# A change to a kernel

A Trainium2 kernel in raw Bass. Each change is traced through the code before it is run; then its result is given, and at the end why.

## The inputs

From the reference program:

~~~python
D_MODEL = 1024
BATCH = 1
SEQ = 256
DEPTH = 1
CTX_LEN = 256
GRID_W = 64
N_HEADS = 8
HEAD_DIM = 64
D_ATTN = N_HEADS * 2 * HEAD_DIM
D_HYENA = D_MODEL
SHORT_CONV = 3
FILTER_EMB = 33
FILTER_ORDER = 64
DECAY_TARGET = 1e-2
FAST_DECAY_PCT = 0.3
SLOW_DECAY_PCT = 1.5
D_FF = 2816
ROPE_THETA = 10000.0
Q_BLOCK = 128
N_MOD = 9
N_PROJ = 3 * D_HYENA + 3 * D_ATTN + 2 * D_MODEL
SPLITS = (3 * D_HYENA, 3 * D_HYENA + D_ATTN, 3 * D_HYENA + 2 * D_ATTN, 3 * D_HYENA + 3 * D_ATTN)
EPS = 1e-6
RWKV_HEAD = 64
RWKV_HEADS = 8
RWKV_DIM = RWKV_HEADS * RWKV_HEAD
W_LORA = 64
A_LORA = 64
G_LORA = 128
DECAY_SCALE = math.exp(-0.5)
LNX_EPS = 64e-5
ATT_HEADS = 8
ATT_KV_HEADS = 2
ATT_HEAD = 64
ATT_DIM = ATT_HEADS * ATT_HEAD
KV_DIM = ATT_KV_HEADS * ATT_HEAD
WINDOW = 128
BLOCK = 128
NEG_INF = -1e30
N_EXPERTS = 16
CAPACITY_FACTOR = 2
EXPERT_FF = 1024
NORM_EPS = 1e-6
RWKV_COLS = 3 * RWKV_DIM + G_LORA + 2 * W_LORA + 2 * A_LORA
_drawn_inputs = setup_inputs
def setup_inputs(seed=0):
    out = dict(first_inputs(seed))
    for name, value in second_inputs(seed + 1).items():
        if name != "x":
            out[name + "_2"] = value
    return out
def setup_inputs(seed=0):
    import zlib
    import numpy as np
    out = dict(_drawn_inputs(seed))
    spreads = {}
    factors = {'norm_g': 3.218,
     'hy_conv_b': 47.46,
     'filt_b1': 5.152,
     'filt_b2': 4.894,
     'filt_b3': 3.166,
     'filt_freq': 8.0,
     'lambda_q1': 5.025,
     'lambda_k1': 7.134,
     'subln_g': 92.349,
     'w_up_f_2': 3.54,
     'w_up_b_2': 3.886,
     'k_k_2': 200.0,
     'ln_x_b_2': 7.825,
     'attn_sink_2': 14.864,
     'a_up_f_2': 2.703,
     'a_up_b_2': 2.935,
     'k_a_2': 3.783,
     'ln_x_w_2': 2.955}
    for name, (base, spread) in spreads.items():
        noise = np.random.default_rng([zlib.crc32(name.encode()), seed]).standard_normal(out[name].shape)
        drawn = base * np.exp(spread * noise) if base else spread * noise
        out[name] = jnp.asarray(drawn.astype(out[name].dtype))
    for name, factor in factors.items():
        out[name] = (out[name] * factor).astype(out[name].dtype)
    return out
~~~

## The kernel

This version passes the check below. Parts that the changes do not touch are left out, as marked.

~~~python
import math
import numpy as np
import concourse.bass as bass
from concourse import mybir
from contextlib import ExitStack
P = 128
D = 1024
T = 256
KD = D // P
D_FF = 2816
FT = D_FF // P
N_MOD = 9
HEADS = 8
N_EXP = 16
CAP = 2 * T // N_EXP
FFT = 2 * T
SLAB = 16 * P
RING = 4
EX_RING = 16
GROUP = 4
N_GROUPS = N_EXP // GROUP
LAM_INIT = 0.8 - 0.6 * math.exp(-0.3 * 0)
DECAY_SCALE = math.exp(-0.5)
EPS = 1e-6
LNX_EPS = 64e-5
RW_TILES = [13, 14, 4, 5, 6, 7, 0, 1, 2, 3, 8, 9, 10, 11, 12]
US_K, US_R, US_V, US_G = 2, 6, 10, 14
COLS = [("b_ada", 72), ("g", 48), ("cw0", 24), ("cw1", 24), ("cw2", 24), ("cb", 24), ("hyb", 8), ("subg", 1),
# ... lines 29 to 33 left out
    COL0[_n] = _at
    _at += _c
N_COLS = _at
DENSE = [("ada_head", 8), ("ffn1_in", FT + 28), ("ffn1_out", 11), ("z", 12), ("qk", 8), ("v", 4), ("gates", 8),
         ("hyout", 4), ("daout", 4), ("wo", 4), ("ffn2_in", FT), ("ffn2_out", 11), ("rwkv", 18.5 + 8)]
N_DENSE = int(math.ceil(sum(n for _, n in DENSE)))
def _rot(n, banks=(0, 1, 2, 3)):
    return {b: len(range(i, n, len(banks))) for i, b in enumerate(banks)}
STAGES = [("mlp", {5: 3}), ("lam", {7: 1}), ("w4", _rot(8)), ("knorm", {5: 1}), ("kdft", _rot(10)),
          ("ada_head", {7: 2, 6: 2}), ("ffn1_in", {0: 11, 1: 11, 2: 11, 3: 11, 7: 7, 6: 7}), ("ffn1_out", _rot(8)),
          ("z", _rot(24)), ("qk", {**_rot(16), 5: 8, 6: 8}), ("ut", {5: 2, 6: 2}), ("v", _rot(16)),
          ("uspec", {0: 2, 1: 2, 2: 2, 3: 2}), ("yinv", _rot(8)), ("gates", _rot(16)),
          ("att", {0: 8, 1: 8, 2: 8, 3: 8, 5: 8, 6: 8, 7: 8}), ("onorm", {5: 1, 0: 1, 1: 1, 2: 1, 3: 1}),
          ("hyout", _rot(8)), ("daout", _rot(8)), ("wo", _rot(8)),
# ... lines 48 to 56 left out
FILLS = {}
# ... lines 58 to 62 left out
def constants():
# ... lines 64 to 71 left out
    decay = np.exp(-t * np.abs(deltas)).astype(f32)
# ... lines 73 to 83 left out
    fwd = np.concatenate([re, im, alt], axis=1)
    bwd = np.concatenate([re, -im, alt], axis=1)
    bwd[0] = 0.0
    fk = np.concatenate([fwd, bwd], axis=0)
    out["FK"] = fk.reshape(4, P, 5 * P).transpose(1, 0, 2).reshape(P, 20 * P).astype(f32)
    inv = np.concatenate([2 * re.T, 2 * im.T], axis=0) / FFT
    inv[0] = 1.0 / FFT
    inv[T] = last / FFT
# ... lines 92 to 114 left out
    for half in range(2):
        for par in range(2):
# ... lines 117 to 134 left out
N_SMALL = 4 * P + 1 + 64 + CAP + 4
N_MASKS = 2 * 4 * P + 14 * P + 2 * T
def blocks(w):
    k, n = w.shape
    return w.reshape(k // P, P, n // P, P).transpose(2, 0, 1, 3)
def slabs(b):
    b = b.reshape(-1, P, P)
    pad = -len(b) % 16
    if pad:
        b = np.concatenate([b, np.zeros((pad, P, P), b.dtype)])
    return b.reshape(-1, 16, P, P).transpose(0, 2, 1, 3).reshape(-1, P, SLAB)
def wide(w, n=256):
    return w.reshape(KD, P, -1, n).transpose(2, 1, 0, 3).reshape(-1, P, KD * n)
def k_pairs(w):
    return w.reshape(KD // 2, 2, P, D).transpose(0, 2, 1, 3).reshape(KD // 2, P, SLAB)
def cols(v):
    return v.reshape(-1, P).T
def pad_rows(v):
    return np.concatenate([v, np.zeros((P - v.shape[0], v.shape[1]), v.dtype)], axis=0)
def lay_out(inp):
    g = {k: np.asarray(v) for k, v in inp.items()}
    ada = np.stack([k_pairs(g["w_ada"][0][:, m * D:m * D + D]) for m in range(N_MOD)])
    def ffn_in(w):
        b = blocks(w)
        return np.stack([b[:FT], b[FT:]], axis=1)
    f1 = ffn_in(g["w_ff_in"][0, 0])
    mixed = []
    for i in range(5):
        mixed += [ada[2 + i], slabs(f1[4 * i:4 * i + 4])]
    mixed += [ada[7], ada[8], slabs(f1[20:22])]
    w_in = g["w_in"][0]
    w2 = g["w_in_2"][0]
    b2 = blocks(w2)
    order = [h for j in range(4) for h in (j, 4 + j)]
    qcols = np.concatenate([np.arange(1920 + 64 * h, 1920 + 64 * h + 64) for h in order])
# ... lines 170 to 173 left out
        blocks(g["w_proj_rwkv_2"][0]).reshape(-1, P, P), blocks(g["w_proj_attn_2"][0][arows]).reshape(-1, P, P),
        blocks(g["w_out_2"][0]).reshape(-1, P, P)])
    dense = np.concatenate([
        ada[0], ada[1], *mixed, slabs(blocks(g["w_ff_out"][0, 0])), slabs(blocks(w_in[:, :5 * D])),
        wide(w_in[:, 5 * D:6 * D]), slabs(blocks(w_in[:, 6 * D:])), slabs(blocks(g["w_hy_out"][0])),
        slabs(blocks(g["w_da_out"][0])), slabs(blocks(g["w_o"][0])), slabs(ffn_in(g["w_ff_in"][0, 1])),
        slabs(blocks(g["w_ff_out"][0, 1])), slabs(second)])
    assert dense.shape == (N_DENSE, P, SLAB), dense.shape
    gate, up, down = (np.stack([k_pairs(w) for w in g[n][0]]).reshape(N_GROUPS, GROUP, KD // 2, P, SLAB).swapaxes(1, 2)
                      for n in ("exp_w_gate_2", "exp_w_up_2", "exp_w_down_2"))
    gate_up = np.stack([gate, up], axis=2).reshape(N_GROUPS, -1, P, SLAB)
    experts = np.concatenate([gate_up, down.reshape(N_GROUPS, -1, P, SLAB)], axis=1).reshape(-1, P, SLAB)
    xT = g["x"][0].T.reshape(KD, P, T)
    cT = g["ctx"][0].T.reshape(KD, P, T)
    tokens = np.concatenate([xT, cT], axis=2).transpose(1, 0, 2).reshape(P, KD * 2 * T)
    cond = np.stack([cols(g["c"][0]), cols(g["c_ctx"])], axis=2).reshape(P, KD * 2)
    def mu(v):
        return v.reshape(15, P)[RW_TILES].T
# ... lines 192 to 207 left out
    filt = np.concatenate([w1, g["filt_w2"][0], g["filt_w3"][0]], axis=1)
    lora = np.concatenate([
        np.concatenate([g["w_up_f_2"][0], g["w_up_b_2"][0]], axis=0),
        np.concatenate([g["a_up_f_2"][0], g["a_up_b_2"][0]], axis=0), g["g_up_2"][0]], axis=1)
    router = g["w_router_2"][0].reshape(KD, P, N_EXP).transpose(1, 0, 2).reshape(P, KD * N_EXP)
    out = {"dense": dense, "experts": experts, "tokens": tokens, "cond": cond, "cols": cc, "filt": filt,
           "w4": g["filt_w4"][0], "lora": lora, "router": router}
    out.update(constants())
    return {k: np.ascontiguousarray(v) for k, v in out.items()}
_ARRAYS = ["dense", "experts", "tokens", "cond", "cols", "filt", "w4", "lora", "router", "zT", "decay", "Fu", "FK",
           "Finv", "rope", "small", "headbc", "masks"]
def build(nc, dram, out_dram):
    fp32 = mybir.dt.float32
    ALU = mybir.AluOpType
    ACT = mybir.ActivationFunctionType
    AXX = mybir.AxisListType.X
    mult, add, sub, mx_op, mn_op = ALU.mult, ALU.add, ALU.subtract, ALU.max, ALU.min
    ds = bass.ds
    ctx = ExitStack()
    with ctx:
        def sb(name, shape):
            return ctx.enter_context(nc.sbuf_tensor(name, shape, fp32))
        def sem(name):
            return ctx.enter_context(nc.semaphore(name))
        PAGE = 2048
        N_PAGES = 23
        arena = sb("arena", [P, N_PAGES * PAGE])
        def page(at, words, a=None):
            lo = int(at * PAGE)
            v = arena[:, lo:lo + words]
            return v if a is None else v.rearrange("p (n a) -> p n a", a=a)
        ring = [page(i, SLAB, P) for i in range(RING)]
        ring_wide = [page(i, SLAB, 256) for i in range(RING)]
        ring_flat = [page(i, SLAB) for i in range(RING)]
        EX_PAGES = [*range(11, 23), *range(RING)]
# ... lines 243 to 245 left out
        router = sb("router", [P, KD * N_EXP])
        mods = sb("mods", [P, N_MOD * KD * 2])
        cond = sb("cond", [P, KD * 2])
# ... lines 249 to 251 left out
        sd = sb("sd", [P, 512])
# ... lines 253 to 255 left out
        filt = page(20, 3 * 64)[0:64]
        zT = page(20.25, T)[0:33]
        fh = sb("fh", [64, 4 * T])
        tiny = sb("tiny", [P, 64])
        def c(name, j=0, n=1):
            return col_sb[:, COL0[name] + j:COL0[name] + j + n]
# ... lines 262 to 273 left out
        cond_v = cond_s[:, :].rearrange("p (k r) -> p k r", r=32)
# ... lines 275 to 278 left out
        def mod(m, r):
            return mods_v[:, m, :, r]
        def g(i):
            return c("g", 8 * i, 8)
        X = page(4, 4096, 512)
        h1 = page(6, 4096, 512)
        hid1 = page(8, FT * 512, 512)
        y1 = page(14, 4096, 512)
        hfil = page(8, 4096, 1024)
        habs = page(10, 4096, 1024)
        FK = page(12, 20 * P, 5 * P)
        decay = page(13.5, 2048, 1024)
        w4 = page(14.5, 2048)
        Kspec = page(16, 5 * 1024, 1024)
        Fu = page(18.5, 1024, 512)
        Finv = page(19, 1024, 256)
        rope = page(19.5, 512, 256)
# ... lines 296 to 301 left out
        Y = page(12, 4096, 1024)
# ... lines 303 to 305 left out
        gates = page(12, 4096, 256)
# ... lines 307 to 317 left out
        lora = page(17, 1024)
# ... lines 319 to 322 left out
        US = page(8, 15 * 256, 256)
# ... lines 324 to 341 left out
        QQ = page(15, 4096, 128)
        KT = page(17, 2048, 128)
        BT = page(18, 2048, 128)
        AM = page(19, 8192, 512)
        XT = page(4, 2048, 128)
# ... lines 347 to 349 left out
        NL = page(10.5, 1024, 128)
# ... lines 351 to 369 left out
        OH = page(10, 1024, 512)
        OHW = page(8, 1024, 512)
        OHT = page(10.5, 1024, 256)
# ... lines 373 to 383 left out
        ps = [ctx.enter_context(nc.psum_tensor(f"bank{i}", [P, 512], fp32)) for i in range(8)]
        slab_loaded = [sem(f"slab_loaded{i}") for i in range(RING)]
        slab_started = sem("slab_started")
        ex_loaded = [sem(f"ex_loaded{i}") for i in range(EX_RING)]
        ex_started = sem("ex_started")
        full = [sem(f"full{i}") for i in range(8)]
        evac = [sem(f"evac{i}") for i in range(8)]
        consts_in = sem("consts_in")
        filters_in = sem("filters_in")
        tokens_in = sem("tokens_in")
        spectra_in = sem("spectra_in")
        masks_in = sem("masks_in")
        eps_set = sem("eps_set")
        cond_zero = sem("cond_zero")
# ... lines 398 to 404 left out
        router_in = sem("router_in")
# ... lines 406 to 442 left out
        SCATTER = (2, 3, 5, 6)
        def take(pe, stage, b, k):
            v = FILLS[stage][b] + k
            if not (isinstance(v, int) and v == 0):
                pe.wait_ge(evac[b], v)
        def got(eng, stage, b, k):
            eng.wait_ge(full[b], FILLS[stage][b] + k + 1)
        def evacuated(eng, stage, b, k):
            eng.wait_ge(evac[b], FILLS[stage][b] + k + 1)
        class Steps:
            def __init__(self, eng, s):
                self.eng, self.s, self.n = eng, s, 0
            def do(self, ins):
                self.n += 1
                ins.then_inc(self.s, 1)
            def settle(self):
                self.eng.wait_ge(self.s, self.n)
        class Stream:
            def __init__(self, eng, loaded, started, slots, n):
                self.eng, self.loaded, self.started, self.slots, self.n = eng, loaded, started, slots, n
                self.slab, self.at, self.turn = 0, 0, 0
            def block(self):
                first = self.at == 0
                if first:
                    s = self.slab % self.n
                    self.eng.wait_ge(self.loaded[s], 16 * (self.slab // self.n + 1) + self.turn)
                blk_ap = self.slots[self.slab % self.n][:, self.at, :]
                self.at = (self.at + 1) % 16
                if self.at == 0:
                    self.slab += 1
                return blk_ap, first
            def whole(self, slots):
                assert self.at == 0
                s = self.slab % self.n
                self.eng.wait_ge(self.loaded[s], 16 * (self.slab // self.n + 1) + self.turn)
                self.slab += 1
                return slots[s]
            def loop(self, i, per):
                assert self.at == 0 and per % self.n == 0
                self.turn = i * (16 * per // self.n)
            def end_loop(self, per, turns):
                self.turn = 0
                self.slab += per * (turns - 1)
        @block.sync
        def _(sp):
# ... lines 488 to 502 left out
            for j in range(EX_RING):
                if j == EX_RING - RING:
                    sp.wait_ge(h_ready, 5)
                sp.dma_start(ex_flat[j], dram["experts"][j]).then_inc(ex_loaded[j], 16)
            with sp.Fori(1, 12 * N_EXP // EX_RING) as i:
                for j in range(EX_RING):
# ... lines 509 to 539 left out
        def _(pe):
            mm = nc.tensor.matmul
            st = Stream(pe, slab_loaded, slab_started, ring, RING)
            def product(out, k_tiles, rhs, last_sem=None):
                for k in range(k_tiles):
                    w, first = st.block()
                    ins = mm(out, lhsT=w, rhs=rhs(k), start=k == 0, stop=k == k_tiles - 1)
                    if first:
                        ins.then_inc(slab_started, 1)
                if last_sem is not None:
                    ins.then_inc(last_sem, 1)
            def stat(r, j, n):
                pe.wait_ge(sq_ready, 8 * r + j + 1)
                if j == 0 and r > 0:
                    pe.wait_ge(evac[4], r)
                mm(ps[4][:, 0:n], lhsT=ones, rhs=sq_v[:, j % 2, 0:n], start=j == 0, stop=j == 7)\
                    .then_inc(sq_used if j < 7 else full[4], 1)
            def tiles(stage, count, k_tiles, rhs, n=T, after=None):
                for t in range(count):
                    b = t % 4
                    take(pe, stage, b, t // 4)
                    product(ps[b][:, 0:n], k_tiles, rhs, full[b])
                    if after:
                        after(t)
            def ada_sums(stage, k):
                take(pe, stage, 7, k)
                for kp in range(KD // 2):
                    slab = st.whole(ring_flat)
                    for q_ in range(4):
                        half, par = q_ // 2, q_ % 2
                        ins = mm(ps[7][32 * q_:32 * q_ + 32, :], lhsT=cond_v[:, 2 * kp + par, :],
                                 rhs=slab[:, par * D + half * 512:par * D + half * 512 + 512],
                                 start=kp == 0, stop=kp == KD // 2 - 1)
                        if q_ == 0:
                            ins.then_inc(slab_started, 1)
                ins.then_inc(full[7], 1)
            def ada_columns(stage, k, k_rows):
                evacuated(pe, stage, 7, k_rows)
                take(pe, stage, 6, k)
                for j in range(4):
                    ins = mm(ps[6][:, 4 * j:4 * j + 4], lhsT=ada_rows[:, j * P:j * P + P], rhs=adasel,
                             start=True, stop=True)
                ins.then_inc(full[6], 1)
# ... lines 583 to 595 left out
            for j in range(KD):
                stat(0, j, 512)
            pe.wait_ge(sin_ready, 3)
            pe.wait_ge(spectra_in, 16 * 6)
            for n in range(8):
                tt, qq = n % 2, n // 2
                take(pe, "w4", n % 4, n // 4)
                mm(ps[n % 4][:, :], lhsT=fh[:, tt * P:tt * P + P], rhs=w4[0:64, qq * 512:qq * 512 + 512],
                   start=True, stop=True).then_inc(full[n % 4], 1)
            pe.wait_ge(cond_ready, 1)
            for k in range(2):
                ada_sums("ada_head", k)
                ada_columns("ada_head", k, k)
            pe.wait_ge(habs_ready, 8)
            take(pe, "knorm", 5, 0)
            for ct in range(KD):
                for kt in range(4):
                    ins = mm(ps[5][:, ct:ct + 1], lhsT=habs[:, kt, ct * P:ct * P + P],
                             rhs=nobwd0 if kt == 2 else ones[:, 0:1], start=kt == 0, stop=kt == 3)
            ins.then_inc(full[5], 1)
            for n in range(10):
                take(pe, "kdft", n % 4, n // 4)
                for kt in range(4):
                    ins = mm(ps[n % 4][:, :], lhsT=FK[:, kt, (n // 2) * P:(n // 2) * P + P],
                             rhs=hfil[:, kt, (n % 2) * 512:(n % 2) * 512 + 512], start=kt == 0, stop=kt == 3)
                ins.then_inc(full[n % 4], 1)
            def ffn(stage, r, src, hid, n, with_ada):
                def pair(q_, use):
                    for b in (2 * (q_ % 2), 2 * (q_ % 2) + 1):
                        take(pe, stage + "_in", b, use)
                        product(ps[b][:, 0:n], KD, lambda k: src[:, k, 0:n], full[b])
                per = 8 if with_ada else 4
                with pe.Fori(0, 5) as i:
                    st.loop(i, per)
                    if with_ada:
                        ada_sums(stage + "_in", i)
                    for q_ in range(4):
                        pair(q_, i * 2 + q_ // 2)
                        if with_ada and q_ == 0:
                            ada_columns(stage + "_in", i, i)
                st.end_loop(per, 5)
                if with_ada:
                    for k in (5, 6):
                        ada_sums(stage + "_in", k)
                        ada_columns(stage + "_in", k, k)
                pair(0, 10)
                pair(1, 10)
                evacuated(pe, stage + "_in", 1, 10)
                evacuated(pe, stage + "_in", 3, 10)
                tiles(stage + "_out", KD, FT, lambda k: hid[:, k, 0:n], n,
                      lambda t: stat(r, t - 1, n) if t else None)
                stat(r, KD - 1, n)
            pe.wait_ge(h_ready, 1)
            ffn("ffn1", 1, h1, hid1, 512, True)
            for j in range(KD):
                stat(2, j, 512)
            pe.wait_ge(h_ready, 2)
            tiles("z", 24, KD, lambda k: h1[:, k, 0:T])
            def rotate(n):
                evacuated(pe, "qk", n % 4, n // 4)
                take(pe, "qk", 5 + n % 2, n // 2)
                mm(ps[5 + n % 2][:, 0:T], lhsT=perm, rhs=raw_v[:, n % 2, :], start=True, stop=True)\
                    .then_inc(full[5 + n % 2], 1)
# ... lines 659 to 673 left out
            for s in range(4):
                slot = st.slab % RING
                pe.wait_ge(slab_loaded[slot], 16 * (st.slab // RING + 1))
                for tt in range(4):
                    n = 4 * s + tt
                    take(pe, "v", tt, s)
                    for k in range(KD):
                        ins = mm(ps[tt][:, 0:256], lhsT=h1[:, k, tt * P:tt * P + P], rhs=ring_wide[slot][:, k, :],
                                 start=k == 0, stop=k == KD - 1)
                        if tt == 0 and k == 0:
                            ins.then_inc(slab_started, 1)
                    ins.then_inc(full[tt], 1)
                st.slab += 1
# ... lines 687 to 704 left out
            tiles("gates", 16, KD, lambda k: h1[:, k, 0:T])
            def scores(hd):
                for qb in range(2):
                    for m in range(2):
                        b = 2 * m + qb
                        take(pe, "att", b, hd)
                        mm(ps[b][:, :], lhsT=q_sb[64 * m:64 * m + 64, hd, qb * P:qb * P + P],
                           rhs=kT[64 * m:64 * m + 64, hd, :], start=True, stop=True).then_inc(full[b], 1)
# ... lines 713 to 786 left out
            def to_tokens(b, k, src):
                take(pe, "toks", b, k)
                for j in range(4):
                    ins = nc.tensor.transpose(ps[b][:, j * P:j * P + P], src(j), ident)
                ins.then_inc(full[b], 1)
# ... lines 792 to 925 left out
            def band_scores(n):
                j, par = n // 2, n % 2
                b = n % 4
                take(pe, "batt", b, n // 4)
                for qb in range(2):
                    ins = mm(ps[b][:, qb * T:qb * T + T], lhsT=qa[64 * par:64 * par + 64, j, qb * P:qb * P + P],
                             rhs=qa[64 * par:64 * par + 64, 4, :], start=True, stop=True)
                ins.then_inc(full[b], 1)
# ... lines 934 to 1002 left out
            ex = Stream(pe, ex_loaded, ex_started, ex_flat, EX_RING)
            def group_product(banks, kp, lhs):
                slab = [ex.whole(ex_flat) for _ in range(GROUP)]
                for par in range(2):
                    for half in range(2):
                        for e in range(GROUP):
                            ins = mm(ps[banks[half]][32 * e:32 * e + 32, :], lhsT=lhs[:, 2 * kp + par, CAP * e:CAP * e + CAP],
                                     rhs=slab[e][:, par * D + half * 512:par * D + half * 512 + 512],
                                     start=kp == 0 and par == 0, stop=kp == KD // 2 - 1 and par == 1)
                            if par == half == e == 0:
                                ins.then_inc(ex_started, GROUP)
                        if kp == KD // 2 - 1 and par == 1:
                            ins.then_inc(full[banks[half]], 1)
# ... lines 1016 to 1057 left out
        def _(act):
            A = nc.scalar.activation
            act.dma_start(filt, dram["filt"]).then_inc(filters_in, 16)
            act.dma_start(zT, dram["zT"]).then_inc(filters_in, 16)
            act.dma_start(w4[0:64, :], dram["w4"]).then_inc(spectra_in, 16)
            act.dma_start(page(13.5, 2048), dram["decay"]).then_inc(spectra_in, 16)
            act.dma_start(page(12, 20 * P), dram["FK"]).then_inc(spectra_in, 16)
            act.dma_start(page(18.5, 1024), dram["Fu"]).then_inc(spectra_in, 16)
            act.dma_start(page(19, 1024), dram["Finv"]).then_inc(spectra_in, 16)
            act.dma_start(page(19.5, 512), dram["rope"]).then_inc(spectra_in, 16)
            act.dma_start(router[:, :], dram["router"]).then_inc(router_in, 16)
            def square(r, j, src, n):
                if j >= 2:
                    act.wait_ge(sq_used, 7 * r + j - 1)
                elif r:
                    act.wait_ge(full[4], r)
                A(sq_v[:, j % 2, 0:n], src, ACT.Square).then_inc(sq_ready, 1)
            def root(r, n):
                act.wait_ge(full[4], r + 1)
                A(sd[:, 0:n], ps[4][:, 0:n], ACT.Sqrt, bias=eps[:, 0:1], scale=1.0 / D).then_inc(evac[4], 1)
            act.wait_ge(consts_in, 48)
            act.wait_ge(cond_zero, 1)
            A(cond_v[:, :, 0:2], cond[:, :].rearrange("p (k r) -> p k r", r=2), ACT.Silu).then_inc(cond_ready, 1)
            for n in range(3):
                act.wait_ge(arg_ready, n + 1)
# ... lines 1083 to 1087 left out
                square(0, j, X[:, j, :], 512)
            act.wait_ge(eps_set, 2)
            root(0, 512)
            for n in range(8):
                tt, qq = n % 2, n // 2
                kt, lo = (qq // 2) * 2 + tt, (qq % 2) * 512
                evacuated(act, "w4", n % 4, n // 4)
                A(habs[:, kt, lo:lo + 512], hfil[:, kt, lo:lo + 512], ACT.Abs).then_inc(habs_ready, 1)
            for n in range(10):
                got(act, "kdft", n % 4, n // 4)
                A(Kspec[:, n // 2, (n % 2) * 512:(n % 2) * 512 + 512], ps[n % 4][:, :], ACT.Copy)\
                    .then_inc(evac[n % 4], 1)
            def ffn(stage, r, y, n):
                def gate(q_, use):
                    b = 2 * (q_ % 2)
                    got(act, stage + "_in", b, use)
                    act.wait_ge(evac[b + 1], FILLS[stage + "_in"][b + 1] + use)
                    A(sil_v[:, q_ % 2, 0:n], ps[b][:, 0:n], ACT.Silu).then_inc(evac[b], 1)
                with act.Fori(0, 5) as i:
                    for q_ in range(4):
                        gate(q_, i * 2 + q_ // 2)
                gate(0, 10)
                gate(1, 10)
                leave(stage + "_out", r, y, n)
            def leave(stage, r, y, n):
                for t in range(KD):
                    got(act, stage, t % 4, t // 4)
                    A(y[:, t, 0:n], ps[t % 4][:, 0:n], ACT.Copy).then_inc(evac[t % 4], 1)
                    evacuated(act, stage, t % 4, t // 4)
                    square(r, t, y[:, t, 0:n], n)
                root(r, n)
            ffn("ffn1", 1, y1, 512)
            for j in range(KD):
                act.wait_ge(x_ready, 1 + j // 4)
                square(2, j, X[:, j, :], 512)
            root(2, 512)
            for n in range(24):
                got(act, "z", n % 4, n // 4)
                A((x0, u, zv)[n // 8][:, n % 8, :], ps[n % 4][:, 0:T], ACT.Identity, bias=c("cb", n),
                  scale=c("cw1", n)).then_inc(z_scaled, 1)
            for n in range(16):
# ... lines 1129 to 1131 left out
                if n >= 8:
                    A(kT[:, n - 8, T:2 * T], ps[n % 4][:, T:2 * T], ACT.Copy)
                A(raw_v[:, n % 2, :], ps[n % 4][:, 0:T], ACT.Copy).then_inc(evac[n % 4], 1)
            for n in range(16):
                s, tt = n // 4, n % 4
                got(act, "v", tt, s)
                A(vtok[:, tt, s * 256:s * 256 + 256], ps[tt][:, 0:256], ACT.Copy).then_inc(evac[tt], 1)
            act.wait_ge(y_ready, 4)
            act.dma_start(page(18.5, HEADS * P)[0:HEADS], dram["headbc"]).then_inc(headbc_in, 16)
            act.wait_ge(kn_ready, 1)
            for ct in range(KD):
                got(act, "yinv", ct % 4, ct // 4)
                A(yc[:, ct, :], ps[ct % 4][:, 0:T], ACT.Copy, scale=tiny[:, 8 + ct:9 + ct]).then_inc(evac[ct % 4], 1)
            for n in range(16):
                got(act, "gates", n % 4, n // 4)
                A(gates[:, n, :], ps[n % 4][:, 0:T], ACT.Sigmoid).then_inc(evac[n % 4], 1)
            def exps(hd):
                act.wait_ge(nm_ready, hd + 1)
                o = 4 * (hd % 2)
                for b in range(4):
                    A(prob[:, o + b, :], ps[b][:, :], ACT.Exp, bias=tiny[:, 16 + o + b:17 + o + b],
                      scale=0.125, accum_out=tiny[:, 24 + o + b:25 + o + b]).then_inc(evac[b], 1)
            exps(0)
            for hd in range(HEADS):
# ... lines 1156 to 1160 left out
                got(act, "att", 7, hd)
                A(oT[:, hd, :], ps[7][:, 0:T], ACT.Copy).then_inc(evac[7], 1)
                evacuated(act, "att", 7, hd)
                A(osq[:, hd, :], oT[:, hd, :], ACT.Square).then_inc(osq_ready, 1)
# ... lines 1165 to 1168 left out
            act.wait_ge(mix_ready, 1)
            act.dma_start(masks, dram["masks"]).then_inc(masks_in, 16)
            act.dma_start(lora, dram["lora"][:, 0:1024]).then_inc(masks_in, 16)
            act.dma_start(g_up, dram["lora"][:, 1024:1536]).then_inc(masks_in, 16)
            for j in range(KD):
                act.wait_ge(x_ready, 3 + j // 4)
# ... lines 1175 to 1242 left out
            def band_exps(n):
                act.wait_ge(nm_ready, HEADS + n + 1)
                o, head = 2 * (n % 2), n // 2 + 4 * (n % 2)
                for qb in range(2):
                    A(bp[:, o + qb, :], bs[:, o + qb, :], ACT.Exp, bias=tiny[:, 16 + o + qb:17 + o + qb],
                      accum_out=tiny[:, 20 + o + qb:21 + o + qb])
                A(tiny[:, 24 + o:26 + o], tiny[:, 16 + o:18 + o], ACT.Exp, bias=c("sink", head)).then_inc(es_ready, 1)
# ... lines 1250 to 1293 left out
        def _(dve):
            V = nc.vector
# ... lines 1296 to 1298 left out
            def inverse_root(r, n):
                dve.wait_ge(evac[4], r + 1)
                do(V.reciprocal(rstd[:, 0:n], sd[:, 0:n]))
# ... lines 1302 to 1314 left out
            def residual(y, parts, src, dst, n):
                settle()
                for half in range(2):
                    js = slice(4 * half, 4 * half + 4)
                    for j in range(4 * half, 4 * half + 4):
                        for lo, hi, gn_ in parts:
                            do(stt(y[:, j, lo:hi], y[:, j, lo:hi], gn_[:, j:j + 1], rstd[:, lo:hi], mult, mult))
                    settle()
                    tt_(dst[:, js, 0:n], src[:, js, 0:n], y[:, js, 0:n], add).then_inc(x_ready, 1)
            TWO_PI_HI, TWO_PI_LO = 6.28125, 2 * math.pi - 6.28125
            ROUND = 1.5 * 2.0 ** 23
            PI = 3.1415925
            dve.wait_ge(consts_in, 48)
            for n in range(3):
# ... lines 1329 to 1340 left out
                ts_(a, a, PI, -PI, mn_op, mx_op).then_inc(arg_ready, 1)
            tt_(tiny[0:64, 0:2], c("lam", 0, 2)[0:64], c("lam", 2, 2)[0:64], mult).then_inc(prod_ready, 1)
            evacuated(dve, "lam", 7, 0)
            do(stt(tiny[:, 4:5], tiny[:, 3:4], LAM_INIT, tiny[:, 2:3], sub, sub))
            inverse_root(0, 512)
            dve.wait_ge(spectra_in, 96)
            for n in range(8):
                tt, qq = n % 2, n // 2
                kt, lo = (qq // 2) * 2 + tt, (qq % 2) * 512
                got(dve, "w4", n % 4, n // 4)
                tt_(hfil[:, kt, lo:lo + 512], ps[n % 4][:, :], decay[:, tt, lo:lo + 512], mult).then_inc(evac[n % 4], 1)
            def ada_sums(stage, k):
                got(dve, stage, 7, k)
                V.tensor_copy(ada_rows[:, :], ps[7][:, :]).then_inc(evac[7], 1)
            def ada_columns(stage, k, m):
                got(dve, stage, 6, k)
                tt_(mods[:, :].rearrange("p (m h j r) -> p m j h r", m=N_MOD, h=2, r=2)[:, m, :, :, :],
                    ps[6][:, 0:16].rearrange("p (m j h r) -> p m j h r", m=1, h=2, r=2),
                    c("b_ada", 0, 72).rearrange("p (m h j) -> p m j h", m=N_MOD, h=2)[:, m, :, :].unsqueeze(4)
                    .to_broadcast([P, 1, 4, 2, 2]), add).then_inc(evac[6], 1)
# ... lines 1361 to 1372 left out
            def ffn_in(stage, hid, n, with_ada):
                def up(q_, use, at):
                    b = 2 * (q_ % 2)
                    dve.wait_ge(evac[b], FILLS[stage + "_in"][b] + use + 1)
                    got(dve, stage + "_in", b + 1, use)
                    tt_(hid[:, at, 0:n], sil_v[:, q_ % 2:q_ % 2 + 1, 0:n], ps[b + 1][:, 0:n].unsqueeze(1), mult)\
                        .then_inc(evac[b + 1], 1)
                with dve.Fori(0, 5) as i:
                    if with_ada:
                        ada_sums(stage + "_in", i)
                    for q_ in range(4):
                        up(q_, i * 2 + q_ // 2, ds(i * 4 + q_, 1))
                        if with_ada and q_ == 0:
                            ada_columns(stage + "_in", i, ds(i + 2, 1))
                if with_ada:
                    for k in (5, 6):
                        ada_sums(stage + "_in", k)
                        ada_columns(stage + "_in", k, slice(k + 2, k + 3))
                up(0, 10, slice(20, 21))
                up(1, 10, slice(21, 22))
            ffn_in("ffn1", hid1, 512, True)
            evacuated(dve, "ffn1_in", 6, 6)
            for r in range(2):
                do(stt(gain_v[:, 2 + r, :], mod(2, r), 0.5, g(1), mult, mult))
                do(stt(gain_v[:, r, :], mod(4, r), 1.0, g(2), add, mult))
# ... lines 1398 to 1407 left out
                if n >= 16:
                    evacuated(dve, "z", b, n // 4)
                    tt_(u[:, n - 16, :], u[:, n - 16, :], dst, mult).then_inc(u_ready, 1)
            for n in range(16):
                b = 5 + n % 2
                dst = q_sb[:, n, :] if n < 8 else kT[:, n - 8, 0:T]
                got(dve, "qk", b, n // 2)
# ... lines 1415 to 1421 left out
            for n in range(4):
                kt, half = n // 2, n % 2
                got(dve, "ut", 5 + half, kt)
                V.tensor_copy(utok[:, kt, half * 512:half * 512 + 512], ps[5 + half][:, :]).then_inc(evac[5 + half], 1)
            for i in range(4):
                j, half = i // 2, i % 2
# ... lines 1428 to 1434 left out
                do(tt_(Y[:, j, o], ps[br][:, :], Kspec[:, j, o], mult))
                tt_(Y[:, 2 + j, o], ps[br][:, :], Kspec[:, 2 + j, o], mult).then_inc(evac[br], 1)
                got(dve, "uspec", bi, j)
                do(tt_(rt, ps[bi][:, :], Kspec[:, 2 + j, o], mult))
# ... lines 1439 to 1449 left out
            def maxima(hd):
                o = 4 * (hd % 2)
                for b in range(4):
                    got(dve, "att", b, hd)
                    do(V.tensor_reduce(tiny[:, 16 + o + b:17 + o + b], ps[b][:, :], AXX, mx_op))
                settle()
                ts_(tiny[:, 16 + o:20 + o], tiny[:, 16 + o:20 + o], -0.125, None, mult).then_inc(nm_ready, 1)
# ... lines 1457 to 1488 left out
            def gated_add(stage, dst, gts):
                for t in range(KD):
                    got(dve, stage, t % 4, t // 4)
                    settle()
                    tt_(rt[:, 0:T], ps[t % 4][:, 0:T], gts[:, KD + t, :], mult).then_inc(evac[t % 4], 1)
                    evacuated(dve, stage, t % 4, t // 4)
                    ins = tt_(dst[:, t, :], dst[:, t, :], rt[:, 0:T], add)
                    if t < KD - 1:
                        do(ins)
                ins.then_inc(mix_ready, 1)
# ... lines 1499 to 1660 left out
            def band_maxima(n):
                b, o, head = n % 4, 2 * (n % 2), n // 2 + 4 * (n % 2)
                got(dve, "batt", b, n // 4)
                stt(bs[:, o:o + 2, :], dist, 2.0 ** -(head + 1), ps[b][:, :].rearrange("p (q n) -> p q n", n=T), mult, add)\
                    .then_inc(evac[b], 1)
                evacuated(dve, "batt", b, n // 4)
                do(V.tensor_reduce(tiny[:, 16 + o:18 + o], bs[:, o:o + 2, :], AXX, mx_op))
                settle()
                ts_(tiny[:, 16 + o:18 + o], tiny[:, 16 + o:18 + o], c("sink", head), -1.0, mx_op, mult)\
                    .then_inc(nm_ready, 1)
# ... lines 1671 to 1773 left out
def kernel(**inputs):
    import concourse.bacc as bacc
    from concourse.bass_utils import run_bass_kernel_spmd
    nc = bacc.Bacc("TRN2", target_bir_lowering=False, num_devices=1)
    laid = lay_out(inputs)
    dram = {n: nc.dram_tensor(f"{n}_dram", laid[n].shape, mybir.dt.from_np(laid[n].dtype), kind="ExternalInput").ap()
            for n in _ARRAYS}
    out = nc.dram_tensor("out_dram", (P, KD * T), mybir.dt.float32, kind="ExternalOutput").ap()
    build(nc, dram, out)
    r = run_bass_kernel_spmd(nc, [{f"{n}_dram": laid[n] for n in _ARRAYS}], core_ids=[0])
    y = r.results[0]["out_dram"].reshape(P, KD, T)
    return np.ascontiguousarray(y.transpose(2, 1, 0).reshape(1, T, D))
~~~

## The check

Each version is built for the chip and then run in the instruction-level simulator with its race detector on. The run must end, and the outputs must be finite and agree with the reference within bounds. A version can fail by a data race, a semaphore race, a deadlock, NaN or inf, wrong values, a read of memory that it has not written, or a refusal by the build. The simulator fills memory that was never written with NaN and refuses most reads of bytes that still belong to an earlier tile.

## Change 1, to the kernel above

~~~diff
--- before.py
+++ after.py
@@ -34,14 +34,14 @@
     COL0[_n] = _at
     _at += _c
 N_COLS = _at
-DENSE = [("ada_head", 8), ("ffn1_in", FT + 28), ("ffn1_out", 11), ("z", 12), ("qk", 8), ("v", 4), ("gates", 8),
+DENSE = [("ada_head", 8), ("ffn1_in", FT + 20), ("ffn1_out", 11), ("z", 12 + 8), ("qk", 8), ("v", 4), ("gates", 8),
          ("hyout", 4), ("daout", 4), ("wo", 4), ("ffn2_in", FT), ("ffn2_out", 11), ("rwkv", 18.5 + 8)]
 N_DENSE = int(math.ceil(sum(n for _, n in DENSE)))
 def _rot(n, banks=(0, 1, 2, 3)):
     return {b: len(range(i, n, len(banks))) for i, b in enumerate(banks)}
-STAGES = [("mlp", {5: 3}), ("lam", {7: 1}), ("w4", _rot(8)), ("knorm", {5: 1}), ("kdft", _rot(10)),
-          ("ada_head", {7: 2, 6: 2}), ("ffn1_in", {0: 11, 1: 11, 2: 11, 3: 11, 7: 7, 6: 7}), ("ffn1_out", _rot(8)),
-          ("z", _rot(24)), ("qk", {**_rot(16), 5: 8, 6: 8}), ("ut", {5: 2, 6: 2}), ("v", _rot(16)),
+STAGES = [("mlp", {5: 3}), ("lam", {7: 1}), ("w4", _rot(8)), ("knorm", {5: 1}),
+          ("ada_head", {7: 2, 6: 2}), ("ffn1_in", {0: 11, 1: 11, 2: 11, 3: 11, 7: 5, 6: 5}), ("ffn1_out", _rot(8)),
+          ("kdft", _rot(10)), ("z", {**_rot(24), 7: 2, 6: 2}), ("qk", {**_rot(16), 5: 8, 6: 8}), ("ut", {5: 2, 6: 2}), ("v", _rot(16)),
           ("uspec", {0: 2, 1: 2, 2: 2, 3: 2}), ("yinv", _rot(8)), ("gates", _rot(16)),
           ("att", {0: 8, 1: 8, 2: 8, 3: 8, 5: 8, 6: 8, 7: 8}), ("onorm", {5: 1, 0: 1, 1: 1, 2: 1, 3: 1}),
           ("hyout", _rot(8)), ("daout", _rot(8)), ("wo", _rot(8)),
@@ -84,8 +84,9 @@
     fwd = np.concatenate([re, im, alt], axis=1)
     bwd = np.concatenate([re, -im, alt], axis=1)
     bwd[0] = 0.0
-    fk = np.concatenate([fwd, bwd], axis=0)
-    out["FK"] = fk.reshape(4, P, 5 * P).transpose(1, 0, 2).reshape(P, 20 * P).astype(f32)
+    fk = np.concatenate([fwd, bwd], axis=0).reshape(4, P, 5 * P).transpose(1, 0, 2).astype(f32)
+    out["FK"] = fk[:, :, :4 * P].reshape(P, 16 * P)
+    out["FKalt"] = fk[:, :, 4 * P:].reshape(P, 4 * P)
     inv = np.concatenate([2 * re.T, 2 * im.T], axis=0) / FFT
     inv[0] = 1.0 / FFT
     inv[T] = last / FFT
@@ -160,9 +161,12 @@
     f1 = ffn_in(g["w_ff_in"][0, 0])
     mixed = []
     for i in range(5):
-        mixed += [ada[2 + i], slabs(f1[4 * i:4 * i + 4])]
-    mixed += [ada[7], ada[8], slabs(f1[20:22])]
+        for q in range(4):
+            mixed += [ada[2 + i][q:q + 1], slabs(f1[4 * i + q:4 * i + q + 1])]
+    mixed += [slabs(f1[20:22])]
     w_in = g["w_in"][0]
+    zs, late = slabs(blocks(w_in[:, :3 * D])), np.concatenate([ada[7], ada[8]])
+    z = [a[i:i + 1] for i in range(12) for a in (zs, late) if i < len(a)]
     w2 = g["w_in_2"][0]
     b2 = blocks(w2)
     order = [h for j in range(4) for h in (j, 4 + j)]
@@ -174,7 +178,7 @@
         blocks(g["w_proj_rwkv_2"][0]).reshape(-1, P, P), blocks(g["w_proj_attn_2"][0][arows]).reshape(-1, P, P),
         blocks(g["w_out_2"][0]).reshape(-1, P, P)])
     dense = np.concatenate([
-        ada[0], ada[1], *mixed, slabs(blocks(g["w_ff_out"][0, 0])), slabs(blocks(w_in[:, :5 * D])),
+        ada[0], ada[1], *mixed, slabs(blocks(g["w_ff_out"][0, 0])), *z, slabs(blocks(w_in[:, 3 * D:5 * D])),
         wide(w_in[:, 5 * D:6 * D]), slabs(blocks(w_in[:, 6 * D:])), slabs(blocks(g["w_hy_out"][0])),
         slabs(blocks(g["w_da_out"][0])), slabs(blocks(g["w_o"][0])), slabs(ffn_in(g["w_ff_in"][0, 1])),
         slabs(blocks(g["w_ff_out"][0, 1])), slabs(second)])
@@ -214,7 +218,7 @@
            "w4": g["filt_w4"][0], "lora": lora, "router": router}
     out.update(constants())
     return {k: np.ascontiguousarray(v) for k, v in out.items()}
-_ARRAYS = ["dense", "experts", "tokens", "cond", "cols", "filt", "w4", "lora", "router", "zT", "decay", "Fu", "FK",
+_ARRAYS = ["dense", "experts", "tokens", "cond", "cols", "filt", "w4", "lora", "router", "zT", "decay", "Fu", "FK", "FKalt",
            "Finv", "rope", "small", "headbc", "masks"]
 def build(nc, dram, out_dram):
     fp32 = mybir.dt.float32
@@ -284,11 +288,12 @@
         h1 = page(6, 4096, 512)
         hid1 = page(8, FT * 512, 512)
         y1 = page(14, 4096, 512)
-        hfil = page(8, 4096, 1024)
+        hfil = page(20, 4096, 1024)
         habs = page(10, 4096, 1024)
-        FK = page(12, 20 * P, 5 * P)
-        decay = page(13.5, 2048, 1024)
-        w4 = page(14.5, 2048)
+        FK = page(22, 16 * P, 4 * P)
+        FK_alt = page(13.5, 4 * P, P)
+        decay = page(8, 2048, 1024)
+        w4 = page(9, 2048)
         Kspec = page(16, 5 * 1024, 1024)
         Fu = page(18.5, 1024, 512)
         Finv = page(19, 1024, 256)
@@ -391,6 +396,7 @@
         consts_in = sem("consts_in")
         filters_in = sem("filters_in")
         tokens_in = sem("tokens_in")
+        decay_in = sem("decay_in")
         spectra_in = sem("spectra_in")
         masks_in = sem("masks_in")
         eps_set = sem("eps_set")
@@ -561,18 +567,19 @@
                     product(ps[b][:, 0:n], k_tiles, rhs, full[b])
                     if after:
                         after(t)
-            def ada_sums(stage, k):
-                take(pe, stage, 7, k)
-                for kp in range(KD // 2):
-                    slab = st.whole(ring_flat)
-                    for q_ in range(4):
-                        half, par = q_ // 2, q_ % 2
-                        ins = mm(ps[7][32 * q_:32 * q_ + 32, :], lhsT=cond_v[:, 2 * kp + par, :],
-                                 rhs=slab[:, par * D + half * 512:par * D + half * 512 + 512],
-                                 start=kp == 0, stop=kp == KD // 2 - 1)
-                        if q_ == 0:
-                            ins.then_inc(slab_started, 1)
-                ins.then_inc(full[7], 1)
+            def ada_sums(stage, k, kp):
+                if kp == 0:
+                    take(pe, stage, 7, k)
+                slab = st.whole(ring_flat)
+                for q_ in range(4):
+                    half, par = q_ // 2, q_ % 2
+                    ins = mm(ps[7][32 * q_:32 * q_ + 32, :], lhsT=cond_v[:, 2 * kp + par, :],
+                             rhs=slab[:, par * D + half * 512:par * D + half * 512 + 512],
+                             start=kp == 0, stop=kp == KD // 2 - 1)
+                    if q_ == 0:
+                        ins.then_inc(slab_started, 1)
+                if kp == KD // 2 - 1:
+                    ins.then_inc(full[7], 1)
             def ada_columns(stage, k, k_rows):
                 evacuated(pe, stage, 7, k_rows)
                 take(pe, stage, 6, k)
@@ -596,7 +603,7 @@
             for j in range(KD):
                 stat(0, j, 512)
             pe.wait_ge(sin_ready, 3)
-            pe.wait_ge(spectra_in, 16 * 6)
+            pe.wait_ge(decay_in, 32)
             for n in range(8):
                 tt, qq = n % 2, n // 2
                 take(pe, "w4", n % 4, n // 4)
@@ -604,7 +611,8 @@
                    start=True, stop=True).then_inc(full[n % 4], 1)
             pe.wait_ge(cond_ready, 1)
             for k in range(2):
-                ada_sums("ada_head", k)
+                for kp in range(KD // 2):
+                    ada_sums("ada_head", k, kp)
                 ada_columns("ada_head", k, k)
             pe.wait_ge(habs_ready, 8)
             take(pe, "knorm", 5, 0)
@@ -613,12 +621,14 @@
                     ins = mm(ps[5][:, ct:ct + 1], lhsT=habs[:, kt, ct * P:ct * P + P],
                              rhs=nobwd0 if kt == 2 else ones[:, 0:1], start=kt == 0, stop=kt == 3)
             ins.then_inc(full[5], 1)
-            for n in range(10):
-                take(pe, "kdft", n % 4, n // 4)
-                for kt in range(4):
-                    ins = mm(ps[n % 4][:, :], lhsT=FK[:, kt, (n // 2) * P:(n // 2) * P + P],
-                             rhs=hfil[:, kt, (n % 2) * 512:(n % 2) * 512 + 512], start=kt == 0, stop=kt == 3)
-                ins.then_inc(full[n % 4], 1)
+            def filter_spectrum(tiles_):
+                for n in tiles_:
+                    take(pe, "kdft", n % 4, n // 4)
+                    for kt in range(4):
+                        part = FK_alt[:, kt, :] if n // 2 == 4 else FK[:, kt, (n // 2) * P:(n // 2) * P + P]
+                        ins = mm(ps[n % 4][:, :], lhsT=part, rhs=hfil[:, kt, (n % 2) * 512:(n % 2) * 512 + 512],
+                                 start=kt == 0, stop=kt == 3)
+                    ins.then_inc(full[n % 4], 1)
             def ffn(stage, r, src, hid, n, with_ada):
                 def pair(q_, use):
                     for b in (2 * (q_ % 2), 2 * (q_ % 2) + 1):
@@ -627,17 +637,13 @@
                 per = 8 if with_ada else 4
                 with pe.Fori(0, 5) as i:
                     st.loop(i, per)
+                    for q_ in range(4):
+                        if with_ada:
+                            ada_sums(stage + "_in", i, q_)
+                        pair(q_, i * 2 + q_ // 2)
                     if with_ada:
-                        ada_sums(stage + "_in", i)
-                    for q_ in range(4):
-                        pair(q_, i * 2 + q_ // 2)
-                        if with_ada and q_ == 0:
-                            ada_columns(stage + "_in", i, i)
+                        ada_columns(stage + "_in", i, i)
                 st.end_loop(per, 5)
-                if with_ada:
-                    for k in (5, 6):
-                        ada_sums(stage + "_in", k)
-                        ada_columns(stage + "_in", k, k)
                 pair(0, 10)
                 pair(1, 10)
                 evacuated(pe, stage + "_in", 1, 10)
@@ -647,10 +653,18 @@
                 stat(r, KD - 1, n)
             pe.wait_ge(h_ready, 1)
             ffn("ffn1", 1, h1, hid1, 512, True)
+            pe.wait_ge(spectra_in, 16 * 5)
+            filter_spectrum(range(4))
             for j in range(KD):
                 stat(2, j, 512)
+            filter_spectrum(range(4, 10))
             pe.wait_ge(h_ready, 2)
-            tiles("z", 24, KD, lambda k: h1[:, k, 0:T])
+            def late_ada(t):
+                if t % 2 and t < 16:
+                    ada_sums("z", t // 8, t // 2 % 4)
+                if t in (9, 17):
+                    ada_columns("z", t // 16, t // 16)
+            tiles("z", 24, KD, lambda k: h1[:, k, 0:T], T, late_ada)
             def rotate(n):
                 evacuated(pe, "qk", n % 4, n // 4)
                 take(pe, "qk", 5 + n % 2, n // 2)
@@ -1059,13 +1073,8 @@
             A = nc.scalar.activation
             act.dma_start(filt, dram["filt"]).then_inc(filters_in, 16)
             act.dma_start(zT, dram["zT"]).then_inc(filters_in, 16)
-            act.dma_start(w4[0:64, :], dram["w4"]).then_inc(spectra_in, 16)
-            act.dma_start(page(13.5, 2048), dram["decay"]).then_inc(spectra_in, 16)
-            act.dma_start(page(12, 20 * P), dram["FK"]).then_inc(spectra_in, 16)
-            act.dma_start(page(18.5, 1024), dram["Fu"]).then_inc(spectra_in, 16)
-            act.dma_start(page(19, 1024), dram["Finv"]).then_inc(spectra_in, 16)
-            act.dma_start(page(19.5, 512), dram["rope"]).then_inc(spectra_in, 16)
-            act.dma_start(router[:, :], dram["router"]).then_inc(router_in, 16)
+            act.dma_start(w4[0:64, :], dram["w4"]).then_inc(decay_in, 16)
+            act.dma_start(page(8, 2048), dram["decay"]).then_inc(decay_in, 16)
             def square(r, j, src, n):
                 if j >= 2:
                     act.wait_ge(sq_used, 7 * r + j - 1)
@@ -1088,15 +1097,22 @@
                 square(0, j, X[:, j, :], 512)
             act.wait_ge(eps_set, 2)
             root(0, 512)
+            act.dma_start(page(22, 16 * P), dram["FK"]).then_inc(spectra_in, 16)
+            act.dma_start(page(13.5, 4 * P), dram["FKalt"]).then_inc(spectra_in, 16)
+            act.dma_start(page(18.5, 1024), dram["Fu"]).then_inc(spectra_in, 16)
+            act.dma_start(page(19, 1024), dram["Finv"]).then_inc(spectra_in, 16)
+            act.dma_start(page(19.5, 512), dram["rope"]).then_inc(spectra_in, 16)
+            act.dma_start(router[:, :], dram["router"]).then_inc(router_in, 16)
             for n in range(8):
                 tt, qq = n % 2, n // 2
                 kt, lo = (qq // 2) * 2 + tt, (qq % 2) * 512
                 evacuated(act, "w4", n % 4, n // 4)
                 A(habs[:, kt, lo:lo + 512], hfil[:, kt, lo:lo + 512], ACT.Abs).then_inc(habs_ready, 1)
-            for n in range(10):
-                got(act, "kdft", n % 4, n // 4)
-                A(Kspec[:, n // 2, (n % 2) * 512:(n % 2) * 512 + 512], ps[n % 4][:, :], ACT.Copy)\
-                    .then_inc(evac[n % 4], 1)
+            def filter_spectrum(tiles_):
+                for n in tiles_:
+                    got(act, "kdft", n % 4, n // 4)
+                    A(Kspec[:, n // 2, (n % 2) * 512:(n % 2) * 512 + 512], ps[n % 4][:, :], ACT.Copy)\
+                        .then_inc(evac[n % 4], 1)
             def ffn(stage, r, y, n):
                 def gate(q_, use):
                     b = 2 * (q_ % 2)
@@ -1117,10 +1133,12 @@
                     square(r, t, y[:, t, 0:n], n)
                 root(r, n)
             ffn("ffn1", 1, y1, 512)
+            filter_spectrum(range(4))
             for j in range(KD):
                 act.wait_ge(x_ready, 1 + j // 4)
                 square(2, j, X[:, j, :], 512)
             root(2, 512)
+            filter_spectrum(range(4, 10))
             for n in range(24):
                 got(act, "z", n % 4, n // 4)
                 A((x0, u, zv)[n // 8][:, n % 8, :], ps[n % 4][:, 0:T], ACT.Identity, bias=c("cb", n),
@@ -1343,7 +1361,7 @@
             evacuated(dve, "lam", 7, 0)
             do(stt(tiny[:, 4:5], tiny[:, 3:4], LAM_INIT, tiny[:, 2:3], sub, sub))
             inverse_root(0, 512)
-            dve.wait_ge(spectra_in, 96)
+            dve.wait_ge(decay_in, 32)
             for n in range(8):
                 tt, qq = n % 2, n // 2
                 kt, lo = (qq // 2) * 2 + tt, (qq % 2) * 512
@@ -1378,20 +1396,16 @@
                     tt_(hid[:, at, 0:n], sil_v[:, q_ % 2:q_ % 2 + 1, 0:n], ps[b + 1][:, 0:n].unsqueeze(1), mult)\
                         .then_inc(evac[b + 1], 1)
                 with dve.Fori(0, 5) as i:
+                    for q_ in range(4):
+                        if with_ada and q_ == 3:
+                            ada_sums(stage + "_in", i)
+                        up(q_, i * 2 + q_ // 2, ds(i * 4 + q_, 1))
                     if with_ada:
-                        ada_sums(stage + "_in", i)
-                    for q_ in range(4):
-                        up(q_, i * 2 + q_ // 2, ds(i * 4 + q_, 1))
-                        if with_ada and q_ == 0:
-                            ada_columns(stage + "_in", i, ds(i + 2, 1))
-                if with_ada:
-                    for k in (5, 6):
-                        ada_sums(stage + "_in", k)
-                        ada_columns(stage + "_in", k, slice(k + 2, k + 3))
+                        ada_columns(stage + "_in", i, ds(i + 2, 1))
                 up(0, 10, slice(20, 21))
                 up(1, 10, slice(21, 22))
             ffn_in("ffn1", hid1, 512, True)
-            evacuated(dve, "ffn1_in", 6, 6)
+            evacuated(dve, "ffn1_in", 6, 4)
             for r in range(2):
                 do(stt(gain_v[:, 2 + r, :], mod(2, r), 0.5, g(1), mult, mult))
                 do(stt(gain_v[:, r, :], mod(4, r), 1.0, g(2), add, mult))
@@ -1408,6 +1422,10 @@
                 if n >= 16:
                     evacuated(dve, "z", b, n // 4)
                     tt_(u[:, n - 16, :], u[:, n - 16, :], dst, mult).then_inc(u_ready, 1)
+                if n in (7, 15):
+                    ada_sums("z", n // 8)
+                if n in (9, 17):
+                    ada_columns("z", n // 16, slice(7 + n // 16, 8 + n // 16))
             for n in range(16):
                 b = 5 + n % 2
                 dst = q_sb[:, n, :] if n < 8 else kT[:, n - 8, 0:T]
~~~

### Trace

1. The diff, hunk by hunk.
   - `DENSE`/`STAGES`: `ffn1_in` 50 to 42 slabs, `z` 12 to 20. `kdft` moves after `ffn1_out`, and banks 7 and 6 get 5 fills in `ffn1_in` and 2 in `z`.
   - `constants`: `FK` is split into `FK` [P,2048] and `FKalt` [P,512].
   - `lay_out`: ada slabs are interleaved into `mixed` and into `z`. `_ARRAYS` gains `FKalt`.
   - Pages: `hfil` 20, `FK` 22, `FK_alt` 13.5, `decay` 8, `w4` 9.
   - New semaphore `decay_in`.
   - PE: `ada_sums` per `kp`, `filter_spectrum`, new ffn loop, `late_ada`.
   - ACT: DMAs split and moved, the `kdft` drain moved after ffn1.
   - DVE: wait on `decay_in`, ada drains moved, last ffn1 fill index 4, late drains in the z loop.

2. Slab totals. Old: 50+12 = 62. New: 42+20 = 62, so `N_DENSE` is unchanged. Before `v` the stream stands at 8+42+11+20+8 = 89, as before (8+50+11+12+8 = 89). Slab alignment at `v` holds.

3. Does the ffn1 order match the stream? `mixed` is ada[2+i][q], then f1[4i+q], of 2x8 = 16 blocks, one slab. PE does `ada_sums(.., i, q_)` (one `whole`) then `pair(q_)` (16 blocks). Per trip that is 8 slabs. i=0: slabs 8..15, slots 0..3 twice, waits 48 and 64. i=1: turn 32 gives 80 and 96. i=4 ends at slab 48, and `end_loop` adds 32 to 16, also 48. Two tail slabs give 50. `at` is 0 at each `whole`. Matches.

4. Does the z order match? `zs` has 24*8/16 = 12 slabs and `late` has 8. The list is zs0, late0, ..., zs7, late7, zs8..zs11. After t=1 slab zs0 is consumed and `ada_sums("z",0,0)` takes late0; t=7 gives (0,3); t=9 gives (1,0); t=15 gives (1,3), late7. Later tiles take zs8..11. Every late call is at odd t, so `at` is 0. One `slab_started` increment per slab remains. The SP refill lines are left out; the count they see is unchanged.

5. Fill counts. Bank 7: lam 1, ada_head 2, so ffn1_in starts at 3 (5 fills) and z at 8 (2 fills). Bank 6: 2, 7, 9 likewise. `evacuated(dve, "ffn1_in", 6, 4)` asks for 2+4+1 = 7 and the last ada column drain brings 7. `kdft` on banks 0..3 is 3,3,2,2 and runs after ffn1_out on PE (0..3, 4..9) and ACT, in the same order as STAGES.

6. Can the ffn loop lock? PE: sums q0, pair0, sums q1, pair1, sums q2, pair2, sums q3 with `full[7]`, pair3, columns. DVE: up0, up1, up2, wait `full[7]`, copy, up3, columns. PE pair2 needs banks 0 and 1 drained by gate0 and up0, which precede the wait for `full[7]`. Columns need `evac[7]`, given before up3. The next trip's `take` on 7 at kp=0 is already met. No cycle. Bank 7 stays an open group while other banks are written. Each q_ has its own 32-partition quadrant, and the Trainium skill puts the clearing of written bits at bank x quadrant, so `start` at kp=0 disturbs neither the others nor the open sums.

7. Can z lock? PE t=9 does `take` 7 for k=1, which needs DVE's copy at n=7. That copy needs the sums ended at t=7. PE then issues columns 0, and DVE drains bank 6 at n=9, needing only t=9. PE t=10 and t=11 need tiles 6 and 7 drained, both before DVE n=9. At n=15 DVE overwrites `ada_rows`; it waited on `full[6]` at n=9, so PE had read them. PE t=17 follows the n=15 copy. Indices 7 and 8 of `mods` are written at n=9 and 17, matching late = ada[7], ada[8]. Closed.

8. Who reads mods 7 and 8? The visible gains use mod(2) and mod(4). Other readers lie in omitted lines. After z, qk's `take` on bank 6 requires both z drains, so reads after qk are ordered by `full[6]`, including DVE's own read after write. Whether an omitted reader sits earlier cannot be read.

9. Pages. `hfil` 20..22 covers `filt` (20) and `zT` (20.25). DVE's first write waits for `full[0]` of w4, a matmul issued after the mlp matmuls; matmuls complete in program order, so the old bytes were read. `hid1` is 11264 words, 8..13.5, over decay, w4 and habs. Its first write waits for an ffn1 `full[1]`, behind PE's w4 and knorm reads; PE waited `habs_ready` 8. DVE's own decay reads are its w4 drains, whose `evac[b]` PE takes before its ffn1_in fills. `FK_alt` 13.5..13.75 sits between hid1 and y1 (14..16). `FK` 22..23 ends the arena exactly. Kspec 16..18.5 clears y1. Closed on printed names.

10. Does hfil reach PE in order? DVE's w4 drains are in `evac[b]`, which ffn1_in `take`s on all four banks before kdft. The Abs reads by ACT finish before any later overwrite: PE waited on `habs_ready`. x0, u and zv, wherever placed, are written only after z fills, which follow the kdft matmuls. ACT issues its kdft drains first.

11. DMA waits. `decay_in`: w4 and decay, 32, waited by PE and DVE in full. `spectra_in`: FK, FKalt, Fu, Finv, rope = 80, waited by PE before kdft. DVE reads rope and Kspec with its direct wait on 96 gone. Is that open? PE waits 80, runs kdft, ACT drains, and z's first `take` on each bank needs all kdft drains; DVE waits on work fed by z. Both Kspec and rope are thus ordered. The Trainium skill warns that DMAs in flight on one semaphore can fill each other's count, and both waits are for the full count.

12. ACT and PE around kdft. PE: kdft 0..3, eight stats, kdft 4..9. ACT: drain 0..3, squares, `root(2)`, drain 4..9. PE n=8 needs the n=4 drain, which ACT gives after `root(2)`, whose `full[4]` precedes n=4 on PE. No cycle. ACT issues the spectra DMAs right after `root(0)`, long before PE waits for them.

13. Data forms. `fk` [P,4,640] sliced at 512 gives 4x512 = 2048 and 4x128 = 512. Tiles 8 and 9 have n//2 = 4 and take `FK_alt`; lower ones index below 512. The sums are the same.

14. `cond_s`, `ada_rows` and `adasel` must now live until z. Their definitions are partly left out; `cond_s[:, :]` and `ada_rows[:, :]` are used like whole tensors, and no printed write touches them in ffn1_out or z. Nothing printed shows a clash.

15. No fault followed from the printed lines. The riskiest new access is PE's late read of `hfil` and `FK` across the whole of ffn1, closed by the page bounds in step 9 and by z's fills coming after the kdft matmuls. The remaining doubt is omitted aliases and early readers of mods 7 and 8. The forecast is a pass.

Verdict before the run: it passes the check (chance of passing: 86 in 100).

### Result

The version passed the check.

## Why change 1 passed

A near version failed with a data race:

~~~text
RaceCondition: Single-core race (core 0)
READ(sd) without proper synchronization with prior op WRITE(sd) which is DVE instruction #192, but this READ is only synchronized with DVE instructions through #187.
Prior Instruction I-6680 : DVE TensorCopy wait:S[full7]>=10 out=[dt.float32@sd_set:[[512, 128], [1, 512]]] in=[dt.float32@bank7_set:[[512, 128], [1, 512]]]  update:S[evac7]++1
Current Instruction I-1216 :  PE Matmult wait:S[evac6]>=7 out=[dt.float32@bank6_set:[[512, 128], [1, 4]]] in=[dt.float32@small_set+609:[[613, 128], [1, 4]], dt.float32@sd_set:[[512, 128], [1, 128]]] start_tensor_calc=True stop_tensor_calc=True tile_size=(128, 128) tile_position=(0, 0) 
~~~

From that version to this one:

~~~diff
--- before.py
+++ after.py
@@ -664,5 +664,5 @@
                     ada_sums("z", t // 8, t // 2 % 4)
                 if t in (9, 17):
-                    ada_columns("z", t // 9 - 1, t // 9 - 1)
+                    ada_columns("z", t // 16, t // 16)
             tiles("z", 24, KD, lambda k: h1[:, k, 0:T], T, late_ada)
             def rotate(n):
@@ -1426,5 +1426,5 @@
                     ada_sums("z", n // 8)
                 if n in (9, 17):
-                    ada_columns("z", n // 9 - 1, slice(6 + n // 9, 7 + n // 9))
+                    ada_columns("z", n // 16, slice(7 + n // 16, 8 + n // 16))
             for n in range(16):
                 b = 5 + n % 2
~~~

The fragile place is the second late ada column pass, where PE reads `ada_rows` that DVE refills in the middle of `z`. Bank 7 enters `z` at 1+2+5 = 8 fills, bank 6 at 2+5 = 7. DVE copies the second row sums after tile 15, waiting for `full[7]` >= 10 and raising `evac[7]` to 10. At t=17, t // 16 is 1, so `evacuated(pe, stage, 7, k_rows)` waits for 8+1+1 = 10: the read follows that copy.

The near version used `t // 9 - 1`, which is 0 at both t=9 and t=17. PE then waited only for `evac[7]` >= 9 and took bank 6 at 7+0 = 7, the `wait:S[evac6]>=7` of the message. The message pairs this read of `sd` with the copy that waits `S[full7]>=10`. It also shows that `ada_rows` lies in `sd`. Its other expression, `6 + n // 9`, gives 7 at both n=9 and n=17, so column set 8 would not be written there (values not run).

The rule comes from the code and the message: a cross-engine read must be ordered after its own producer, here by waiting for the count that this producer raises. The `sd` reuse by `root` also holds. `root(2, 512)` precedes ACT's z work, and the DVE copy at n=7 comes after the wait in `inverse_root` for r=2 and, by the z loop's `settle()`, after its read of `sd`, likely, as that call is left out.

On a chip. No chip run of this version is shown, and a pass in the simulator leaves that open.

The trace in hindsight. The forecast was right. Step 7 decided it, but its key words, "PE t=17 follows the n=15 copy", name no wait. The closing line is `evacuated(pe, stage, 7, k_rows)` with k_rows 1, value 10. Step 14 is false in "no printed write touches them in ffn1_out or z": the message puts `ada_rows` in `sd`, and `leave` of ffn1_out ends in `root(r, n)`, which writes `sd[:, 0:n]`. That write does no harm, since the ffn1_in column reads are over and the late copies come in `z`. The counts of steps 2 to 5 hold on recount. Steps 8, 9 and 14 leaned on left-out definitions or readers; the pass settles their doubts about aliases and early readers of mods 7 and 8 for the simulator only.

To carry over. When a per-item handoff is moved into another loop, evaluate the index expression at every trip that fires, and check that the consumer's wait implies that the producer of that same item has finished.
